# A change to a kernel

A Trainium2 kernel in raw Bass. Each change is traced through the code before it is run; then its result is given, and at the end why.

## The inputs

From the reference program:

~~~python
D_MODEL = 1024
BATCH = 1
SEQ = 512
DEPTH = 1
DEC_BATCH = 8
DEC_SEQ = 4
PAST_LEN = 2048
PAGE_SIZE = 128
HEAD_DIM = 64
H_SB = 8
H_DIL = 8
D_SB = H_SB * HEAD_DIM
D_DIL = H_DIL * HEAD_DIM
DIL_CONFIGS = ((128, 1), (512, 4), (2048, 16))
DIL_SPAN = 128
WIN_MAX = 2048
Q_BLOCK = 128
ROPE_THETA = 10000.0
SB_BIAS_INIT = -6.0
PEER_HEADS = 8
PEER_NKEYS = 128
PEER_N = PEER_NKEYS * PEER_NKEYS
PEER_DKEY = 256
PEER_TOPK = 16
PEER_TOKEN_BLOCK = 256
DN_ALPHA = (2.0 * DEPTH) ** 0.25
DN_BETA = (8.0 * DEPTH) ** -0.25
LN_EPS = 1e-5
kernel_name = 'hybrid_stickbreak_dilated_peer_step'
_drawn_inputs = setup_inputs
def setup_inputs(seed: int = 0) -> dict:
    key = jax.random.key(seed)
    ks = jax.random.split(key, 20)
    n_pages = PAST_LEN // PAGE_SIZE
    n_used = DEC_BATCH * n_pages
    n_pool = n_used + n_used // 4
    page_table = jax.random.permutation(ks[0], n_pool)[:n_used].reshape(DEC_BATCH, n_pages).astype(jnp.int32)
    n_buf = min(WIN_MAX, PAST_LEN)
    d_in = 3 * D_SB + 3 * D_DIL
    col_scale = jnp.concatenate([jnp.ones((2 * D_SB,)), jnp.full((D_SB,), DN_BETA),
                                 jnp.ones((2 * D_DIL,)), jnp.full((D_DIL,), DN_BETA)])
    w_in = jax.random.normal(ks[1], (D_MODEL, d_in), jnp.float32) * (D_MODEL ** -0.5) * col_scale[None, :]
    w_out = jax.random.normal(ks[2], (D_SB + D_DIL, D_MODEL), jnp.float32) * ((D_SB + D_DIL) ** -0.5) * DN_BETA
    return {
        'x_prompt': jax.random.normal(ks[3], (BATCH, SEQ, D_MODEL), jnp.float32),
        'x_sample': jax.random.normal(ks[4], (DEC_BATCH, DEC_SEQ, D_MODEL), jnp.float32),
        'cache_k_sb': jax.random.normal(ks[5], (n_pool, PAGE_SIZE, H_SB, HEAD_DIM), jnp.float32),
        'cache_v_sb': jax.random.normal(ks[6], (n_pool, PAGE_SIZE, H_SB, HEAD_DIM), jnp.float32) * DN_BETA,
        'page_table': page_table,
        'state_k_win': jax.random.normal(ks[7], (DEC_BATCH, n_buf, H_DIL, HEAD_DIM), jnp.float32),
        'state_v_win': jax.random.normal(ks[8], (DEC_BATCH, n_buf, H_DIL, HEAD_DIM), jnp.float32) * DN_BETA,
        'w_in': w_in,
        'w_out': w_out,
        'sb_logit_bias': SB_BIAS_INIT + 0.1 * jax.random.normal(ks[17], (H_SB,), jnp.float32),
        'ln1_g': 1.0 + 0.02 * jax.random.normal(ks[9], (D_MODEL,), jnp.float32),
        'ln1_b': 0.02 * jax.random.normal(ks[10], (D_MODEL,), jnp.float32),
        'peer_wq': jax.random.normal(ks[11], (D_MODEL, PEER_HEADS * PEER_DKEY), jnp.float32) * (D_MODEL ** -0.5),
        'peer_subkeys': jax.random.normal(ks[12], (2, PEER_NKEYS, PEER_DKEY // 2), jnp.float32) * ((PEER_DKEY // 2) ** -0.5),
        'peer_u': jax.random.normal(ks[13], (PEER_N, D_MODEL), jnp.float32) * (D_MODEL ** -0.5),
        'peer_v': jax.random.normal(ks[14], (PEER_N, D_MODEL), jnp.float32) * DN_BETA,
        'ln2_g': 1.0 + 0.02 * jax.random.normal(ks[15], (D_MODEL,), jnp.float32),
        'ln2_b': 0.02 * jax.random.normal(ks[16], (D_MODEL,), jnp.float32),
    }
def setup_inputs(seed=0):
    import zlib
    import numpy as np
    out = dict(_drawn_inputs(seed))
    spreads = {}
    factors = {'sb_logit_bias': 8.0, 'ln2_g': 2.86, 'ln2_b': 2.857}
    for name, (base, spread) in spreads.items():
        noise = np.random.default_rng([zlib.crc32(name.encode()), seed]).standard_normal(out[name].shape)
        drawn = base * np.exp(spread * noise) if base else spread * noise
        out[name] = jnp.asarray(drawn.astype(out[name].dtype))
    for name, factor in factors.items():
        out[name] = (out[name] * factor).astype(out[name].dtype)
    return out
~~~

## The kernel

This version passes the check below. Parts that the changes do not touch are left out, as marked.

~~~python
from contextlib import ExitStack
import numpy as np
import concourse.bass as bass
from concourse import mybir
F32 = mybir.dt.float32
F32R = mybir.dt.float32r
I32 = mybir.dt.int32
U32 = mybir.dt.uint32
ALU = mybir.AluOpType
ACT = mybir.ActivationFunctionType
AX_X = mybir.AxisListType.X
P = 128
D = 1024
KD = D // P
SEQ = 512
DB, DT = 8, 4
NS = DB * DT
N = SEQ + NS
NT = 5
NP = NT * P
H, HD = 8, 64
DH = H * HD
NPAIR = H // 2
PAGES = 16
# ... lines 25 to 33 left out
SCALE = HD ** -0.5
# ... lines 35 to 37 left out
LOWEST = -3.0e38
BANK = 512
# ... lines 40 to 42 left out
NG = NK // GI
NEAR = 4
FAR = 3
NW = NEAR + FAR
K_SLOTS = 8
# ... lines 48 to 54 stand in the diff
WQ_R = 2 * 2 * KD * 2 * P
def constants():
    r = np.arange(P)
    ident = np.eye(P, dtype=np.float32)
    tri = (r[:, None] >= r[None, :]).astype(np.float32)
# ... lines 60 to 65 left out
        for dil in DILS[1:]:
# ... lines 67 to 97 left out
class Steps:
    def __init__(self, eng, sem):
        self.eng, self.sem, self.base, self.n = eng, sem, 0, 0
    def do(self, ins):
        ins.then_inc(self.sem, 1)
        self.n += 1
    def wait(self, back=0):
        self.eng.wait_ge(self.sem, self.base + (self.n - back))
    def link(self, ins):
        self.do(ins)
        self.wait()
    def enter(self, i, per_turn):
        self.start, self.per_turn = self.n, per_turn
        self.base = i * per_turn
    def leave(self, turns):
        assert self.n - self.start == self.per_turn, (self.n - self.start, self.per_turn)
        self.base, self.n = 0, self.start + turns * self.per_turn
def build(nc, x_prompt, x_sample, cache_k_sb, cache_v_sb, page_table, state_k_win, state_v_win,
# ... lines 116 to 119 left out
    with ExitStack() as ctx:
# ... lines 121 to 125 left out
        def sem(name):
            if name not in made:
                made[name] = ctx.enter_context(nc.semaphore(name))
            return made[name]
# ... lines 130 to 146 left out
        def bank(b, n=1):
            return psum[:, b * BANK:(b + n) * BANK]
        x_nat = take(NT * D).rearrange("p (t d) -> p t d", t=NT)
        sq = take(5 * P)
        ident, tri, ones, diag, iota = (sq[:, i * P:(i + 1) * P] for i in range(5))
        small = take(384)
        o_t = take(KD * NP).rearrange("p (c n) -> p c n", c=KD)
# ... lines 154 to 156 left out
        v_n = {k: take(NT * DH).rearrange("p (t d) -> p t d", t=NT) for k in ("sb", "dil")}
        q_s = {k: take(H * NS).rearrange("p (h s) -> p h s", h=H) for k in ("sb", "dil")}
        k_s = {k: take(NPAIR * NS).rearrange("p (c s) -> p c s", c=NPAIR) for k in ("sb", "dil")}
# ... lines 160 to 169 left out
        def end_stage(eng):
            name = eng.engine
            stage[name] = stage.get(name, 0) + 1
            eng.drain().then_inc(over, 1)
            eng.wait_ge(over, 5 * stage[name])
# ... lines 175 to 178 left out
        def own_steps(eng, name):
            if name not in steps:
                steps[name] = Steps(eng, sem(f"{name}_step"))
# ... lines 182 to 200 left out
        def _(sp):
            sp.dma_start(x_nat[:, 0:4, :], x_rows).then_inc(sem("x_prompt_in"), 16)
            sp.wait_ge(sem("tail_cleared"), 1)
            sp.dma_start(x_nat[0:NS, 4, :], xs_rows).then_inc(sem("x_sample_in"), 16)
# ... lines 205 to 214 left out
        def _(pool):
            def rows_out(tile, prompt, sample, name, ready, value):
                pool.wait_ge(sem(ready), value)
                pool.dma_start(prompt, tile[:, 0:4, :]).then_inc(sem(f"{name}_out"), 16)
                if name in ("k_sb", "v_sb"):
                    pool.dma_start(sample, tile[0:NS, 4, :]).then_inc(sem(f"{name}_out"), 16)
# ... lines 221 to 235 left out
            pool.wait_ge(sem("k_dil_out"), (1 + DB) * 16)
        @part("pe")
        def _(pe):
# ... lines 239 to 252 left out
            def turn(c):
                if c < 2:
                    pe.wait_ge(sem("proj_copied"), 5 * c + 5)
                else:
                    pe.wait_ge(sem("roped"), c - 1)
                for t in range(NT):
                    v = 5 * c + t
                    if v >= 4:
                        pe.wait_ge(sem("qk_copied_dve"), v - 3)
                        if (v - 4) // 5 % 2 == 0:
                            pe.wait_ge(sem("q_copied_act"), 5 * ((v - 4) // 10) + (v - 4) % 5 + 1)
                    r = rows_of(t)
                    for pair in range(NPAIR):
                        last = pe.transpose(bank(4 + v % 4)[:, pair * P:pair * P + r],
                                            staged[c % 2][0:r, t, pair * P:(pair + 1) * P], ident[0:r, 0:r])
                    last.then_inc(sem("qk_ready"), 1)
# ... lines 269 to 282 left out
        def _(act):
# ... lines 284 to 292 left out
            def q_copy(c):
                kind = GROUPS[c].split("_")[1]
                for t in range(NT):
# ... lines 296 to 299 left out
                    act.activation(q_z[kind].rearrange("p (c e) n -> p c e n", e=2)[0:64, :, 0, t * P:t * P + r],
                                   src, ACT.Copy).then_inc(sem("q_copied_act"), 1)
# ... lines 302 to 313 left out
        def _(dve):
# ... lines 315 to 359 left out
            for kind in ("sb", "dil"):
                dve.tensor_copy(q_s[kind], q_z[kind][:, :, SEQ:N]).then_inc(sem("sample_apart"), 1)
                dve.tensor_copy(k_s[kind], k_t[kind][:, :, SEQ:N]).then_inc(sem("sample_apart"), 1)
# ... lines 363 to 380 left out
        bias = small[:, 0:8]
# ... lines 382 to 390 left out
        def _(pool):
            pool.wait_ge(sem("v_sb_out"), 2 * 16)
            pool.wait_ge(sem("v_dil_out"), (1 + DB) * 16)
        @part("pe")
        def _(pe):
            def scores(h):
                if h >= 1:
                    pe.wait_ge(sem("sb_logits"), h)
                for kb in range(KB):
                    r = region(kb)
                    pe.matmul(psum[:, r], lhsT=k_t["sb"][:, h // 2, kb * P:(kb + 1) * P],
                              rhs=q_z["sb"][:, h, kb * P:SEQ], start=True, stop=False)
                    last = pe.matmul(psum[:, r.start:r.start + P], lhsT=ident, rhs=diag, start=False, stop=True)
                last.then_inc(sem("sb_scores"), 1)
# ... lines 405 to 431 left out
        def _(act):
            st = own_steps(act, "act")
            def log_part(h):
# ... lines 435 to 440 left out
                act.activation(e, e, ACT.Ln, bias=1.0).then_inc(sem("sb_log"), 1)
            log_part(0)
            for h in range(H):
# ... lines 444 to 446 left out
                act.activation(sb_z[h % 2], sb_z[h % 2], ACT.Exp).then_inc(sem("sb_weights"), 1)
# ... lines 448 to 452 left out
        def _(dve):
            dve.wait_ge(sem("counts_in"), 2 * 16)
            def logits(h):
                dve.wait_ge(sem("sb_scores"), h + 1)
                if h >= 2:
                    dve.wait_ge(sem("sb_out"), h - 1)
                dve.tensor_scalar(sb_z[h % 2], psum[:, 0:WIDE], SCALE, bias[:, h:h + 1], ALU.mult, ALU.add)\
                    .then_inc(sem("sb_logits"), 1)
# ... lines 461 to 486 left out
        def _(pe):
            def scores(h):
                if h >= 1:
                    pe.wait_ge(sem("dl_logits"), 4 * h)
                for qb in range(KB):
                    last = pe.matmul(bank(qb)[:, 0:(qb + 1) * P], lhsT=q_z["dil"][:, h, qb * P:(qb + 1) * P],
                                     rhs=k_t["dil"][:, h // 2, 0:(qb + 1) * P], start=True, stop=True)
                last.then_inc(sem("dl_scores"), 1)
# ... lines 495 to 515 left out
        def _(act):
            def exps(h):
                act.wait_ge(sem("dl_neg"), h + 1)
                for qb in range(KB):
                    a = PT_AT[qb] * P
                    x = dl_p[h % 2][:, a:a + (qb + 1) * P]
                    act.activation(x, x, ACT.Exp, bias=dl_neg[h % 2][:, qb:qb + 1],
                                   accum_out=dl_sum[h % 2][:, qb:qb + 1]).then_inc(sem("dl_exp"), 1)
            exps(0)
            for h in range(H):
# ... lines 526 to 530 left out
                act.activation(dl_t[h % 2], bank(4, 3)[:, 0:WIDE], ACT.Copy).then_inc(sem("dl_turned"), 1)
        @part("dve")
        def _(dve):
            dve.wait_ge(sem("counts_in"), 2 * 16)
            def logits(h):
                dve.wait_ge(sem("dl_scores"), h + 1)
                if h >= 2:
                    dve.wait_ge(sem("dl_turn"), h - 1)
                for qb in range(KB):
                    a, w = PT_AT[qb] * P, (qb + 1) * P
                    dve.tensor_tensor_reduce(out=dl_p[h % 2][:, a:a + w], in0=bank(qb)[:, 0:w], in1=counts[:, qb, 0:w],
                                             scale=SCALE, scalar=LOWEST, op0=ALU.add, op1=ALU.max,
                                             accum_out=dl_max[h % 2][:, qb:qb + 1]).then_inc(sem("dl_logits"), 1)
                dve.wait_ge(sem("dl_logits"), 4 * h + 4)
                dve.tensor_scalar(dl_neg[h % 2], dl_max[h % 2], -1.0, None, ALU.mult).then_inc(sem("dl_neg"), 1)
            logits(0)
            for h in range(H):
# ... lines 548 to 550 left out
                dve.reciprocal(dl_inv[h % 2], dl_sum[h % 2]).then_inc(sem("dl_inverse"), 1)
# ... lines 552 to 558 left out
        def _(pe):
            pe.wait_ge(sem("dl_out_scaled"), H)
# ... lines 561 to 570 left out
        def _(act):
            for u in range(8):
                t, half = u // 2, u % 2
                act.wait_ge(sem("o_t_ready"), u + 1)
                act.activation(o_t[:, 4 * half:4 * half + 4, t * P:(t + 1) * P],
                               bank(u % 4).rearrange("p (c n) -> p c n", c=4), ACT.Copy).then_inc(sem("o_t_copied"), 1)
        for engine in programs:
            programs[engine].append(end_stage)
# ... lines 579 to 585 stand in the diff
        at_r = [0]
        def take_s(cols):
            at_r[0] += cols
            return parts_tensor[:, at_r[0] - cols:at_r[0]]
        k_page = [take(DH) for _ in range(K_SLOTS)]
        v_page = [take(DH) for _ in range(V_SLOTS)]
        ss_e, ss_p, ss_c = (take(SW) for _ in range(3))
        ss_z = take(SW + HT)
        new_z, new_e, new_p = (take(DB * HT) for _ in range(3))
        mask_sb = take(DB * HT)
        k_turned = [take(DH).rearrange("p (c n) -> p c n", c=NPAIR) for _ in range(2)]
# ... lines 597 to 603 stand in the diff
        cache_k = cache_k_sb.rearrange("g p h d -> g p (h d)")
        cache_v = cache_v_sb.rearrange("g p h d -> g p (h d)")
        def by_b(a):
            return a.rearrange("p (b n) -> p b n", b=DB)
        def over_sequences(eng, turn, st=None, per_turn=0):
            turn(0, True, False)
            with eng.Fori(0, DB - 1) as i:
                if st:
                    st.enter(i, per_turn)
                turn(i + 1, True, True)
                if st:
# ... lines 615 to 621 stand in the diff
            def load(b, j, cache, to, free, name):
                g = PAGES * b + j
                page = sp.value_load(pages_sb[0:1, bass.ds(g, 1)], min_val=0, max_val=N_POOL - 1)
                sp.wait_ge(sem(free), g + 1)
                sp.dma_start(to[j % len(to)], cache[bass.ds(page, 1)].rearrange("o p c -> (o p) c"))\
# ... lines 627 to 629 left out
            def values(b, j):
                load(b, j, cache_v, v_page, "page_v_low", "v_page")
            def turn(b, pages, before):
                for s in range(PAGES):
                    if s < PAGES - K_SLOTS and pages:
                        keys(b, K_SLOTS + s)
# ... lines 636 to 642 stand in the diff
            for j in range(K_SLOTS):
                keys(0, j)
            turn(0, True, False)
            with sp.Fori(0, DB - 2) as i:
                turn(i + 1, True, True)
            turn(DB - 1, True, True)
            turn(DB, False, True)
        @part("pe")
# ... lines 651 to 657 stand in the diff
                last = pe.matmul(out[:, :, pair * 8:(pair + 1) * 8].rearrange("p b (e t) -> p b e t", e=2),
                                 lhsT=k_s["sb"][:, pair, :],
                                 rhs=q_s["sb"][:, 2 * pair:2 * pair + 2, :].rearrange("p e (b t) -> p b e t", t=DT),
                                 start=True, stop=True)
            last.then_inc(sem("new_scores"), 1)
            pe.wait_ge(sem("new_softplus"), 1)
            pe.matmul(bank(7)[:, 0:DB * HT], lhsT=tri, rhs=new_p, start=True, stop=True).then_inc(sem("new_sums"), 1)
            def turn_page(b, j):
                pe.wait_ge(sem(f"k_page_{j % K_SLOTS}"), 32 * b + 16 * (j // K_SLOTS) + 16)
                pe.wait_ge(sem("page_copied"), PAGES * b + j + 1)
# ... lines 668 to 671 left out
            def score(b, j):
                if j == 0:
                    pe.wait_ge(sem("seq_logits"), 2 * b + 1)
                pe.wait_ge(sem("page_copied"), PAGES * b + j + 3)
# ... lines 676 to 680 left out
            def sums(b):
# ... lines 682 to 684 left out
                pe.matmul(bank(4).rearrange("p (j n) -> p j n", j=PAGES), lhsT=ones,
                          rhs=by_b(new_p)[:, bass.ds(b, 1), :].to_broadcast([P, PAGES, HT]),
                          start=False, stop=True).then_inc(sem("seq_sums"), 1)
            def weigh(b, j):
                if j == 0:
                    pe.wait_ge(sem("weights_low"), b + 1)
                    pe.wait_ge(sem("seq_rows"), b + 1)
                if j < PAGES:
# ... lines 693 to 699 stand in the diff
                last.then_inc(sem("values_used" if j < PAGES else "seq_out"), 1)
            def turn_out(b):
                pe.wait_ge(sem("seq_rows"), b + 2)
                pe.wait_ge(sem("seq_stored"), 2 * b + 1)
                for pair in range(NPAIR):
                    last = pe.transpose(bank(6)[:, pair * P:(pair + 1) * P], pv_rows[:, pair * P:(pair + 1) * P], ident)
                last.then_inc(sem("seq_turned"), 1)
            def turn(b, pages, before):
                for s in range(PAGES):
                    if pages:
                        turn_page(b, s)
                        if s >= 1:
                            score(b, s - 1)
                    if before:
                        if s == SUMS_AT:
                            sums(b - 1)
                        for j in values_at(s):
                            weigh(b - 1, j)
                if before:
                    weigh(b - 1, PAGES)
                if pages:
                    score(b, PAGES - 1)
                if before:
                    turn_out(b - 1)
            over_sequences(pe, turn)
        @part("act")
        def _(act):
            st = own_steps(act, "act")
            act.drain().then_inc(sem("page_copied"), 2)
            act.activation(v_new_r[:, 0, :], v_n["sb"][:, 4, :], ACT.Copy).then_inc(sem("new_v_high"), 1)
# ... lines 730 to 732 left out
            act.activation(new_e[0:NS], new_e[0:NS], ACT.Ln, bias=1.0).then_inc(sem("new_log"), 1)
            act.wait_ge(sem("new_exponents"), 1)
            act.activation(new_z[0:NS], new_z[0:NS], ACT.Exp).then_inc(sem("new_weights"), 1)
            def turn(b, pages, before):
                for s in range(PAGES):
                    if pages:
                        act.wait_ge(sem("page_scored"), PAGES * b + s + 1)
                        act.wait_ge(sem("page_turned"), PAGES * b + s + 1 + K_SLOTS)
                        act.activation(k_turned[s % 2], bank(s % 2).rearrange("p (c n) -> p c n", c=NPAIR), ACT.Copy)\
                            .then_inc(sem("page_copied"), 1)
                    if not before:
                        continue
                    if s == 0:
                        act.wait_ge(sem("seq_logits"), 2 * b + 1)
                        st.do(act.activation(ss_e, ss_z[:, 0:SW], ACT.Abs))
                    if s == 1:
                        st.wait()
                        st.do(act.activation(ss_e, ss_e, ACT.Exp, scale=-1.0))
                    if s == 2:
                        st.wait()
                        act.activation(ss_e, ss_e, ACT.Ln, bias=1.0).then_inc(sem("seq_log"), 1)
                    if s == EXP_AT:
                        act.wait_ge(sem("seq_exponents"), b)
                        st.do(act.activation(ss_z[:, 0:SW], ss_z[:, 0:SW], ACT.Exp))
                        act.wait_ge(sem("seq_out"), b)
# ... lines 758 to 767 stand in the diff
            st = own_steps(dve, "dve")
            st.link(dve.tensor_copy(bias_ht, bias.rearrange("p (h o) -> p h o", o=1).to_broadcast([P, H, DT])))
            st.do(dve.memset(new_z, 0.0))
            st.do(dve.memset(new_p, 0.0))
            flat_bias = small[:, 8:40]
            dve.wait_ge(sem("mask_in"), 16)
            st.wait()
# ... lines 775 to 778 left out
            dve.tensor_tensor(v_new_r[:, 1, :], v_n["sb"][:, 4, :], v_new_r[:, 0, :], ALU.subtract).then_inc(sem("new_v_low"), 1)
# ... lines 780 to 789 left out
            dve.drain().then_inc(sem("page_v_low"), V_SLOTS)
            dve.drain().then_inc(sem("seq_logits"), 1)
            dve.drain().then_inc(sem("seq_rows"), 1)
            dve.drain().then_inc(sem("seq_stored"), 1)
            def logits(b):
                dve.wait_ge(sem("page_scored"), PAGES * b + PAGES + 2)
                dve.scalar_tensor_tensor(ss_z[:, 0:SW].rearrange("p (j n) -> p j n", j=PAGES),
                                         bank(2).rearrange("p (j n) -> p j n", j=PAGES), SCALE,
                                         flat_bias.rearrange("p (o n) -> p o n", o=1).to_broadcast([P, PAGES, HT]),
                                         ALU.mult, ALU.add).then_inc(sem("seq_logits"), 1)
                dve.tensor_scalar(ss_z[:, SW:SW + HT], by_b(new_z)[:, bass.ds(b, 1), :].rearrange("p o n -> p (o n)"),
                                  1.0, None, ALU.mult).then_inc(sem("seq_logits"), 1)
            def turn(b, pages, before):
                for s in range(PAGES):
                    if not before:
                        continue
                    if s == 3:
# ... lines 807 to 811 left out
                        for step in (2, 4, 8):
                            w = SW - step * HT
                            ins = dve.tensor_tensor(ss_c[:, 0:w], ss_c[:, 0:w], ss_c[:, step * HT:SW], ALU.add)
                            if step < 8:
                                st.link(ins)
                            else:
                                ins.then_inc(sem("seq_suffix"), 1)
                    if s == SUMS_AT:
                        dve.wait_ge(sem("seq_sums"), b)
                        dve.tensor_tensor(ss_z[:, 0:SW], ss_z[:, 0:SW], bank(4), ALU.subtract).then_inc(sem("seq_exponents"), 1)
                    if s == EXP_AT:
# ... lines 823 to 831 stand in the diff
                    dve.tensor_copy(pv_rows[0:2 * HT], bank(5)[0:2 * HT, :]).then_inc(sem("seq_rows"), 1)
                if pages:
                    logits(b)
                if before:
                    dve.wait_ge(sem("seq_turned"), b)
                    cols = pv_cols.rearrange("p (c n) -> p c n", c=NPAIR)
                    st.link(dve.tensor_copy(pv_cols[:, 0:NPAIR * 2 * HT].rearrange("p (c n) -> p c n", c=NPAIR),
                                            bank(6).rearrange("p (c n) -> p c n", c=NPAIR)[:, :, 0:2 * HT]))
                    for e in range(2):
                        r = slice(64 * e, 64 * e + 64)
                        dve.tensor_tensor(o_t[r, 0:4, bass.ds((b - 1) * DT + SEQ, DT)], cols[r, :, e * DT:(e + 1) * DT],
                                          cols[r, :, HT + e * DT:HT + (e + 1) * DT], ALU.add).then_inc(sem("seq_stored"), 1)
# ... lines 844 to 846 left out
        KEYS_IN, VALUES_IN = 16 * DB * PAGES // K_SLOTS, 16 * DB * PAGES // V_SLOTS
        WK = NW * P
        work_era.close()
        take_in(work_era, "windows", ALL_COLUMNS - SAMPLE)
        kw = [take(NW * DH).rearrange("p (m c) -> p m c", m=NW) for _ in range(2)]
        vw = [take(NW * DH).rearrange("p (m c) -> p m c", m=NW) for _ in range(2)]
        kw_t = take(NPAIR * WK).rearrange("p (c n) -> p c n", c=NPAIR)
        q_b = take(NPAIR * HT).rearrange("p (c n) -> p c n", c=NPAIR)
        dw_p = take(WK + NS)
        dw_t = take((NW + 1) * HT).rearrange("p (m n) -> p m n", m=NW + 1)
        window_sb = take(WK)
# ... lines 858 to 863 stand in the diff
        def _(sp):
            sp.dma_start(window_sb[0:HT, :], count_window).then_inc(sem("window_in"), 16)
            sp.dma_start(fresh_sb[0:HT, :], count_fresh).then_inc(sem("window_in"), 16)
            with sp.Fori(0, DB // 2) as i:
                for s in range(2):
                    b = 2 * i + s
                    for x, to, name in ((0, kw, "k"), (1, vw, "v")):
                        sp.wait_ge(sem("kw_turned" if name == "k" else "dw_out"), b + 1)
# ... lines 872 to 874 left out
                        for m in range(FAR):
                            sp.dma_start(to[s][:, NEAR + m, :],
                                         far_rows[x][bass.ds(b, 1), m, :, 0:DT, :].rearrange("o g s c -> (o g) s c"))\
                                .then_inc(sem(f"{name}_page_{s}"), 16)
        @part("pe")
        def _(pe):
# ... lines 881 to 921 stand in the diff
                pool.wait_ge(sem("dw_scores"), b + 1)
                pool.tensor_copy(q_b, q_wide[:, :, bass.ds(b, 1), :].rearrange("p c o n -> p (c o) n"))\
                    .then_inc(sem("q_b_ready"), 1)
# ... lines 925 to 944 stand in the diff
            st.do(dve.memset(dw_p, 0.0))
            st.link(dve.memset(dw_t, 0.0))
            turned = bank(6, 2).rearrange("p (m n) -> p m n", m=NW + 1)
            dve.drain().then_inc(sem("kw_copied_1"), 1)
# ... lines 949 to 989 stand in the diff
        work_era.close()
        era.close()
        h1_r = ctx.enter_context(nc.sbuf_tensor("h1_parts", [P, H1_R], F32R))[:, :]\
            .rearrange("p (s k n) -> p s k n", s=2, k=KD)
        open_era("peer", ALL_COLUMNS - KEPT - H1_R - WQ_R)
# ... lines 995 to 1001 left out
        def layer_norm(dve, st, x, g, b, count, r=P):
            for half in range(2):
                st.do(dve.bn_stats(stats[0:r, half, :], x[:, half * 512:(half + 1) * 512]))
            st.wait()
# ... lines 1006 to 1010 left out
            dve.tensor_tensor(x, x, b[0:r], ALU.add).then_inc(sem("normed"), 1)
# ... lines 1012 to 1017 left out
        def _(pe):
            pe.wait_ge(sem("w_out_in"), 16)
            def turn(t):
                pe.wait_ge(sem("normed"), t + 1)
                for half in range(2):
                    u = 2 * t + half
                    if u >= 4:
                        pe.wait_ge(sem("h1_low"), u - 3)
                    for k in range(4):
                        last = pe.transpose(bank(4 + u % 4)[:, k * P:(k + 1) * P],
                                            x_nat[:, t, (4 * half + k) * P:(4 * half + k + 1) * P], ident)
                    last.then_inc(sem("h1_t_ready"), 1)
# ... lines 1030 to 1041 left out
        def _(act):
            act.wait_ge(sem("eps_set"), 1)
            for t in range(NT):
                act.wait_ge(sem("variance"), t + 1)
                act.activation(deviation, mean_var[:, 1:2], ACT.Sqrt, bias=eps).then_inc(sem("deviation"), 1)
                for half in range(2):
                    u = 2 * t + half
                    act.wait_ge(sem("h1_t_ready"), u + 1)
                    act.activation(h1_r[:, 0, 4 * half:4 * half + 4, t * P:(t + 1) * P],
                                   bank(4 + u % 4).rearrange("p (k n) -> p k n", k=4), ACT.Copy).then_inc(sem("h1_high"), 1)
        @part("dve")
        def _(dve):
# ... lines 1054 to 1056 left out
            def low(t):
                for half in range(2):
# ... lines 1059 to 1061 left out
                    dve.tensor_tensor(h1_r[:, 1, ks, t * P:(t + 1) * P], bank(4 + u % 4).rearrange("p (k n) -> p k n", k=4),
                                      h1_r[:, 0, ks, t * P:(t + 1) * P], ALU.subtract).then_inc(sem("h1_low"), 1)
# ... lines 1064 to 1129 left out
        def _(act):
            def high(g):
# ... lines 1132 to 1134 left out
                act.activation(wq_r[g % 2][:, 0], wq_sb[g % 2], ACT.Copy).then_inc(sem("wq_high"), 1)
# ... lines 1136 to 1148 left out
        def _(dve):
            dve.wait_ge(sem("subkeys_turn"), 1)
            dve.tensor_copy(keys_t, bank(4)[:, 0:2 * P].rearrange("p (c n) -> p c n", c=2)).then_inc(sem("subkeys_turned"), 1)
            def low(g):
                dve.wait_ge(sem("wq_high"), g + 1)
                dve.tensor_tensor(wq_r[g % 2][:, 1], wq_sb[g % 2], wq_r[g % 2][:, 0], ALU.subtract).then_inc(sem("wq_low"), 1)
# ... lines 1155 to 1182 left out
        def top16(dve, st, values, rest, out, index, n):
            for c in range(n):
                st.do(dve.max(out[:, c, 0:8], values[:, c, :]))
            for c in range(n):
                st.wait(n - 1)
# ... lines 1188 to 1190 left out
            for c in range(n):
                st.wait(n - 1)
                st.do(dve.max(out[:, c, 8:16], rest[:, c, :]))
            for c in range(n):
                st.wait(n - 1)
                st.do(dve.max_index(index[:, c, 8:16], out[:, c, 8:16], rest[:, c, :]))
            st.wait()
        @part("act")
        def _(act):
            for t in range(NT):
                act.wait_ge(sem("best_less"), t + 1)
                act.activation(gate_e, gate_e, ACT.Exp).then_inc(sem("gate_exp"), 1)
# ... lines 1203 to 1215 left out
        def _(dve):
            st = own_steps(dve, "dve")
            grid = [PH, TK, TK]
            for t in range(NT):
# ... lines 1220 to 1227 left out
                dve.tensor_tensor(gate_e.rearrange("p (h k) -> p h k", h=PH), best,
                                  best[:, :, 0:1].to_broadcast([P, PH, TK]), ALU.subtract).then_inc(sem("best_less"), 1)
# ... lines 1230 to 1234 left out
                st.wait()
# ... lines 1236 to 1270 left out
        def _(sp):
            def store(c, s, i):
                sp.wait_ge(sem("table_copied"), 4 * c + 8)
                sp.dma_start(gates_dram[bass.ds(c, 1)].rearrange("o p n -> (o p) n"),
                             table[s].rearrange("p i n -> p (i n)")).then_inc(sem(f"table_out_{s}"), 16)
# ... lines 1276 to 1373 left out
        def _(pe):
# ... lines 1375 to 1377 left out
            def turn(g, s, blk):
                x = GI * g + blk
                pe.wait_ge(sem(f"u_in_{blk}"), 16 * g + 16)
                pe.wait_ge(sem("u_low"), 2 * x + 2)
                for k in range(KD):
                    last = pe.transpose(bank(2 * blk, 2)[:, k * P:(k + 1) * P], u_sb[blk][:, k * P:(k + 1) * P], ident)
                last.then_inc(sem("u_turned"), 1)
# ... lines 1385 to 1463 left out
        def _(dve):
# ... lines 1465 to 1491 left out
            def add(g, ks):
# ... lines 1493 to 1593 left out
~~~

## The check

Each version is built for the chip and then run in the instruction-level simulator with its race detector on. The run must end, and the outputs must be finite and agree with the reference within bounds. A version can fail by a data race, a semaphore race, a deadlock, NaN or inf, wrong values, a read of memory that it has not written, or a refusal by the build. The simulator fills memory that was never written with NaN and refuses most reads of bytes that still belong to an earlier tile.

## Change 1, to the kernel above

~~~diff
--- before.py
+++ after.py
@@ -48,7 +48,7 @@
 ALL_COLUMNS = 50176
 KEPT = 2 * NT * D + 5 * P + 384
 ATTENTION = 2 * NT * DH + 2 * (H + NPAIR) * NS + NPAIR * DB * NS
-SAMPLE_R = 3 * 2 * DH + 2 * (PAGES + 1) * H * DT
+SAMPLE_R = 5 * 2 * DH + 2 * (PAGES + 1) * H * DT
 H1_R = 2 * KD * NP
 PARTS = ((0, 0), (0, 1), (1, 0))
 EXPERT_R = 2 * (GI * D + 2 * GI * D + 2 * GI * N)
@@ -579,7 +579,7 @@
         HT = H * DT
         SW = PAGES * HT
         SUMS_AT, EXP_AT, PV_AT = 5, 6, 8
-        V_SLOTS = 4
+        V_SLOTS, V_PARTS = 4, 4
         work_era.close()
         take_in(work_era, "sample", ALL_COLUMNS - SAMPLE - SAMPLE_R)
         parts_tensor = work_era.enter_context(nc.sbuf_tensor("sample_parts", [P, SAMPLE_R], F32R))
@@ -597,7 +597,7 @@
         pv_rows = take(DH)
         PV_N = 2 * HT + 8
         pv_cols = take(NPAIR * PV_N)
-        v_parts = [take_s(2 * DH).rearrange("p (x c) -> p x c", x=2) for _ in range(2)]
+        v_parts = [take_s(2 * DH).rearrange("p (x c) -> p x c", x=2) for _ in range(V_PARTS)]
         v_new_r = take_s(2 * DH).rearrange("p (x c) -> p x c", x=2)
         w_r = take_s(2 * (SW + HT)).rearrange("p (j x n) -> p j x n", j=PAGES + 1, x=2)
         z_pages = ss_z.rearrange("p (j n) -> p j n", j=PAGES + 1)
@@ -615,7 +615,7 @@
                     st.leave(DB - 1)
             turn(DB, False, True)
         def values_at(step):
-            return range(2 * (step - PV_AT), 2 * (step - PV_AT) + 2) if step >= PV_AT else ()
+            return range(2 * (step - PV_AT), 2 * (step - PV_AT) + 2) if PV_AT <= step < PAGES else ()
         @part("sp")
         def _(sp):
             sp.dma_start(mask_sb[0:NS, :], mask_new).then_inc(sem("mask_in"), 16)
@@ -636,7 +636,7 @@
                     if s >= PAGES - K_SLOTS and pages and not (isinstance(b, int) and b == DB - 1):
                         keys(b + 1, s - (PAGES - K_SLOTS))
                     if before:
-                        for j in range(V_SLOTS) if s == 0 else values_at(s):
+                        for j in range(V_SLOTS) if s == 0 else values_at(s + 1):
                             v = j if s == 0 else j + V_SLOTS
                             if v < PAGES:
                                 values(b - 1, v)
@@ -651,7 +651,7 @@
         def _(pe):
             pe.drain().then_inc(sem("page_turned"), K_SLOTS)
             pe.drain().then_inc(sem("page_scored"), 2)
-            pe.drain().then_inc(sem("values_used"), 2)
+            pe.drain().then_inc(sem("values_used"), V_PARTS)
             pe.drain().then_inc(sem("seq_out"), 1)
             out = by_b(bank(6)[0:NS, 0:DB * HT])
             for pair in range(NPAIR):
@@ -693,7 +693,7 @@
                     pe.wait_ge(sem("page_v_low"), PAGES * b + j + V_SLOTS + 1)
                 else:
                     pe.wait_ge(sem("new_v_low"), 1)
-                v = v_parts[j % 2] if j < PAGES else v_new_r
+                v = v_parts[j % V_PARTS] if j < PAGES else v_new_r
                 for x in range(2):
                     last = pe.matmul(bank(5)[0:2 * HT, :], lhsT=w_r[:, j].rearrange("p x n -> p (x n)"), rhs=v[:, x, :],
                                      start=(j == 0 and x == 0), stop=(j == PAGES and x == 1))
@@ -758,10 +758,10 @@
                         st.wait()
                         act.activation(w_r[:, :, 0, :], z_pages, ACT.Copy)\
                             .then_inc(sem("weights_high"), 1)
-                    for j in values_at(s):
+                    for j in values_at(s + 1):
                         act.wait_ge(sem("values_used"), PAGES * (b - 1) + j + 1)
                         act.wait_ge(sem(f"v_page_{j % V_SLOTS}"), 16 * PAGES // V_SLOTS * (b - 1) + 16 * (j // V_SLOTS) + 16)
-                        act.activation(v_parts[j % 2][:, 0], v_page[j % V_SLOTS], ACT.Copy).then_inc(sem("page_v_high"), 1)
+                        act.activation(v_parts[j % V_PARTS][:, 0], v_page[j % V_SLOTS], ACT.Copy).then_inc(sem("page_v_high"), 1)
             over_sequences(act, turn, st, 3)
         @part("dve")
         def _(dve):
@@ -823,9 +823,9 @@
                         dve.wait_ge(sem("weights_high"), b)
                         dve.tensor_tensor(w_r[:, :, 1, :], z_pages, w_r[:, :, 0, :], ALU.subtract)\
                             .then_inc(sem("weights_low"), 1)
-                    for j in values_at(s):
+                    for j in values_at(s + 1):
                         dve.wait_ge(sem("page_v_high"), PAGES * (b - 1) + j + 1)
-                        dve.tensor_tensor(v_parts[j % 2][:, 1], v_page[j % V_SLOTS], v_parts[j % 2][:, 0], ALU.subtract)\
+                        dve.tensor_tensor(v_parts[j % V_PARTS][:, 1], v_page[j % V_SLOTS], v_parts[j % V_PARTS][:, 0], ALU.subtract)\
                             .then_inc(sem("page_v_low"), 1)
                 if before:
                     dve.wait_ge(sem("seq_out"), b + 1)
@@ -858,6 +858,16 @@
         fresh_sb = take(DB * NS)
         dw_max, dw_top, dw_sum, dw_inv = (small[0:HT, 128 + 4 * i:129 + 4 * i] for i in range(4))
         dw_max2 = small[0:HT, 129:130]
+        def over_windows(eng, turn, st=None, per_turn=0):
+            turn(0, 0, 0, False)
+            with eng.Fori(0, DB // 2 - 1) as i:
+                if st:
+                    st.enter(i, per_turn)
+                turn(2 * i + 1, 1, i, True)
+                turn(2 * i + 2, 0, i + 1, True)
+                if st:
+                    st.leave(DB // 2 - 1)
+            turn(DB - 1, 1, DB // 2 - 1, True)
         near_rows = [a.rearrange("b (m p) h d -> b p m (h d)", p=P) for a in (state_k_win, state_v_win)]
         far_rows = [a.rearrange("b (m g s) h d -> b m g s (h d)", g=32, s=16) for a in (state_k_win, state_v_win)]
         @part("sp")
@@ -881,41 +891,48 @@
             pe.drain().then_inc(sem("kw_turned"), 2)
             pe.drain().then_inc(sem("dw_out"), 2)
             pe.drain().then_inc(sem("dw_scores"), 1)
-            with pe.Fori(0, DB // 2) as i:
-                for s in range(2):
-                    b = 2 * i + s
-                    pe.wait_ge(sem(f"k_page_{s}"), KEYS_IN + 64 * i + 64)
-                    for m in range(NW):
-                        pe.wait_ge(sem(f"kw_copied_{m % 2}"), (4 - m % 2) * b + m // 2 + 1)
-                        for pair in range(NPAIR):
-                            last = pe.transpose(bank(m % 2)[:, pair * P:(pair + 1) * P],
-                                                kw[s][:, m, pair * P:(pair + 1) * P], ident)
-                        last.then_inc(sem("kw_turned" if m == NW - 1 else "kw_turn"), 1)
-                    pe.wait_ge(sem("kw_copied_0"), 4 * b + 5)
-                    pe.wait_ge(sem("kw_copied_1"), 3 * b + 4)
-                    pe.wait_ge(sem("q_b_ready"), b + 1)
-                    pe.wait_ge(sem("dw_logits"), 2 * b + 2)
-                    for a, w in ((0, BANK), (BANK, WK - BANK), (WK, NS)):
-                        for pair in range(NPAIR):
-                            rhs = kw_t[:, pair, a:a + w] if a < WK else k_s["dil"][:, pair, :]
-                            last = pe.matmul(bank(2, 2)[0:HT, a:a + w], lhsT=q_b[:, pair, :], rhs=rhs,
-                                             start=(pair == 0), stop=(pair == NPAIR - 1))
-                    last.then_inc(sem("dw_scores"), 1)
-                    pe.wait_ge(sem("dw_scaled"), b + 1)
-                    for m in range(NW + 1):
-                        w = P if m < NW else NS
-                        last = pe.transpose(bank(6, 2)[0:w, m * P:(m + 1) * P], dw_p[:, m * P:m * P + w], ident)
-                    last.then_inc(sem("dw_turn"), 1)
-                    pe.wait_ge(sem("dw_turned"), b + 1)
-                    pe.wait_ge(sem(f"v_page_{s}"), VALUES_IN + 64 * i + 64)
-                    pe.wait_ge(sem("dw_stored"), 2 * b + 1)
-                    for m in range(NW + 1):
-                        v = vw[s][:, m, :] if m < NW else v_n["dil"][:, 4, :]
-                        for pair in range(NPAIR):
-                            last = pe.matmul(bank(5)[:, pair * 8:pair * 8 + 8], lhsT=v[:, pair * P:(pair + 1) * P],
-                                             rhs=dw_t[:, m, pair * 8:pair * 8 + 8],
-                                             start=(m == 0 and pair == 0), stop=(m == NW), skip_group_check=True)
-                    last.then_inc(sem("dw_out"), 1)
+            def turn_keys(b, s, i):
+                pe.wait_ge(sem(f"k_page_{s}"), KEYS_IN + 64 * i + 64)
+                for m in range(NW):
+                    pe.wait_ge(sem(f"kw_copied_{m % 2}"), (4 - m % 2) * b + m // 2 + 1)
+                    for pair in range(NPAIR):
+                        last = pe.transpose(bank(m % 2)[:, pair * P:(pair + 1) * P],
+                                            kw[s][:, m, pair * P:(pair + 1) * P], ident)
+                    last.then_inc(sem("kw_turned" if m == NW - 1 else "kw_turn"), 1)
+            def scores(b):
+                pe.wait_ge(sem("kw_copied_0"), 4 * b + 5)
+                pe.wait_ge(sem("kw_copied_1"), 3 * b + 4)
+                pe.wait_ge(sem("q_b_ready"), b + 1)
+                pe.wait_ge(sem("dw_logits"), 2 * b + 2)
+                for a, w in ((0, BANK), (BANK, WK - BANK), (WK, NS)):
+                    for pair in range(NPAIR):
+                        rhs = kw_t[:, pair, a:a + w] if a < WK else k_s["dil"][:, pair, :]
+                        last = pe.matmul(bank(2, 2)[0:HT, a:a + w], lhsT=q_b[:, pair, :], rhs=rhs,
+                                         start=(pair == 0), stop=(pair == NPAIR - 1))
+                last.then_inc(sem("dw_scores"), 1)
+            def weigh(b, s, i):
+                pe.wait_ge(sem("dw_scaled"), b + 1)
+                for m in range(NW + 1):
+                    w = P if m < NW else NS
+                    last = pe.transpose(bank(6, 2)[0:w, m * P:(m + 1) * P], dw_p[:, m * P:m * P + w], ident)
+                last.then_inc(sem("dw_turn"), 1)
+                pe.wait_ge(sem("dw_turned"), b + 1)
+                pe.wait_ge(sem(f"v_page_{s}"), VALUES_IN + 64 * i + 64)
+                pe.wait_ge(sem("dw_stored"), 2 * b + 1)
+                for m in range(NW + 1):
+                    v = vw[s][:, m, :] if m < NW else v_n["dil"][:, 4, :]
+                    for pair in range(NPAIR):
+                        last = pe.matmul(bank(5)[:, pair * 8:pair * 8 + 8], lhsT=v[:, pair * P:(pair + 1) * P],
+                                         rhs=dw_t[:, m, pair * 8:pair * 8 + 8],
+                                         start=(m == 0 and pair == 0), stop=(m == NW), skip_group_check=True)
+                last.then_inc(sem("dw_out"), 1)
+            def turn(b, s, i, before):
+                turn_keys(b, s, i)
+                scores(b)
+                if before:
+                    weigh(b - 1, 1 - s, i if s == 1 else i - 1)
+            over_windows(pe, turn)
+            weigh(DB - 1, 1, DB // 2 - 1)
         @part("pool")
         def _(pool):
             with pool.Fori(0, DB) as b:
@@ -925,20 +942,19 @@
         @part("act")
         def _(act):
             act.drain().then_inc(sem("kw_copied_0"), 1)
-            with act.Fori(0, DB // 2) as i:
-                for s in range(2):
-                    b = 2 * i + s
-                    act.wait_ge(sem("dw_scores"), b + 1)
-                    for m in range(0, NW, 2):
-                        if m < NW - 1:
-                            act.wait_ge(sem("kw_turn"), (NW - 1) * b + m + 1)
-                        else:
-                            act.wait_ge(sem("kw_turned"), b + 3)
-                        act.activation(kw_t[:, :, m * P:(m + 1) * P], bank(0).rearrange("p (c n) -> p c n", c=NPAIR),
-                                       ACT.Copy).then_inc(sem("kw_copied_0"), 1)
-                    act.wait_ge(sem("dw_top"), b + 1)
-                    act.activation(dw_p[0:HT], dw_p[0:HT], ACT.Exp, bias=dw_top, accum_out=dw_sum)\
-                        .then_inc(sem("dw_exp"), 1)
+            def turn(b, s, i, before):
+                act.wait_ge(sem("dw_scores"), b + 1)
+                for m in range(0, NW, 2):
+                    if m < NW - 1:
+                        act.wait_ge(sem("kw_turn"), (NW - 1) * b + m + 1)
+                    else:
+                        act.wait_ge(sem("kw_turned"), b + 3)
+                    act.activation(kw_t[:, :, m * P:(m + 1) * P], bank(0).rearrange("p (c n) -> p c n", c=NPAIR),
+                                   ACT.Copy).then_inc(sem("kw_copied_0"), 1)
+                act.wait_ge(sem("dw_top"), b + 1)
+                act.activation(dw_p[0:HT], dw_p[0:HT], ACT.Exp, bias=dw_top, accum_out=dw_sum)\
+                    .then_inc(sem("dw_exp"), 1)
+            over_windows(act, turn)
         @part("dve")
         def _(dve):
             st = own_steps(dve, "dve")
@@ -949,41 +965,51 @@
             dve.drain().then_inc(sem("dw_logits"), 2)
             dve.drain().then_inc(sem("dw_stored"), 1)
             dve.wait_ge(sem("window_in"), 2 * 16)
-            with dve.Fori(0, DB // 2) as i:
-                st.enter(i, 6)
-                for s in range(2):
-                    b = 2 * i + s
-                    for m in range(1, NW, 2):
-                        dve.wait_ge(sem("kw_turn"), (NW - 1) * b + m + 1)
-                        dve.tensor_copy(kw_t[:, :, m * P:(m + 1) * P], bank(1).rearrange("p (c n) -> p c n", c=NPAIR))\
-                            .then_inc(sem("kw_copied_1"), 1)
-                    dve.wait_ge(sem("dw_scores"), b + 2)
-                    st.do(dve.tensor_tensor(dw_p[0:HT, WK:WK + NS], bank(2, 2)[0:HT, WK:WK + NS],
-                                              fresh_sb[0:HT, bass.ds(b * NS, NS)], ALU.add))
-                    dve.tensor_tensor_reduce(out=dw_p[0:HT, 0:WK], in0=bank(2, 2)[0:HT, 0:WK], in1=window_sb[0:HT],
-                                             scale=SCALE, scalar=LOWEST, op0=ALU.add, op1=ALU.max, accum_out=dw_max)\
-                        .then_inc(sem("dw_logits"), 1)
-                    st.wait()
-                    dve.tensor_scalar(dw_p[0:HT, WK:WK + NS], dw_p[0:HT, WK:WK + NS], SCALE, None, ALU.mult)\
-                        .then_inc(sem("dw_logits"), 1)
-                    dve.wait_ge(sem("dw_logits"), 2 * b + 4)
-                    st.link(dve.tensor_reduce(dw_max2, dw_p[0:HT, WK:WK + NS], AX_X, ALU.max))
-                    st.link(dve.tensor_tensor(dw_top, dw_max, dw_max2, ALU.max))
-                    dve.tensor_scalar(dw_top, dw_top, -1.0, None, ALU.mult).then_inc(sem("dw_top"), 1)
-                    dve.wait_ge(sem("dw_exp"), b + 1)
-                    dve.reciprocal(dw_inv, dw_sum).then_inc(sem("dw_inverse"), 1)
-                    dve.wait_ge(sem("dw_inverse"), b + 1)
-                    dve.tensor_scalar(dw_p[0:HT], dw_p[0:HT], dw_inv, None, ALU.mult).then_inc(sem("dw_scaled"), 1)
-                    dve.wait_ge(sem("dw_turn"), b + 1)
-                    dve.tensor_copy(dw_t[:, 0:NW, :], turned[:, 0:NW, 0:HT])
-                    dve.tensor_copy(dw_t[0:NS, NW, :], turned[0:NS, NW, 0:HT]).then_inc(sem("dw_turned"), 1)
-                    dve.wait_ge(sem("dw_out"), b + 3)
-                    out = bank(5)[:, 0:HT].rearrange("p (c n) -> p c n", c=NPAIR)
-                    for e in range(2):
-                        r = slice(64 * e, 64 * e + 64)
-                        dve.tensor_scalar(o_t[r, 4:8, bass.ds(b * DT + SEQ, DT)], out[r, :, e * DT:(e + 1) * DT],
-                                          1.0, None, ALU.mult).then_inc(sem("dw_stored"), 1)
-                st.leave(DB // 2)
+            def normalise(b):
+                dve.wait_ge(sem("dw_exp"), b + 1)
+                dve.reciprocal(dw_inv, dw_sum).then_inc(sem("dw_inverse"), 1)
+                dve.wait_ge(sem("dw_inverse"), b + 1)
+                dve.tensor_scalar(dw_p[0:HT], dw_p[0:HT], dw_inv, None, ALU.mult).then_inc(sem("dw_scaled"), 1)
+            def copy_turned(b):
+                dve.wait_ge(sem("dw_turn"), b + 1)
+                dve.tensor_copy(dw_t[:, 0:NW, :], turned[:, 0:NW, 0:HT])
+                dve.tensor_copy(dw_t[0:NS, NW, :], turned[0:NS, NW, 0:HT]).then_inc(sem("dw_turned"), 1)
+            def logits(b):
+                dve.wait_ge(sem("dw_scores"), b + 2)
+                st.do(dve.tensor_tensor(dw_p[0:HT, WK:WK + NS], bank(2, 2)[0:HT, WK:WK + NS],
+                                        fresh_sb[0:HT, bass.ds(b * NS, NS)], ALU.add))
+                dve.tensor_tensor_reduce(out=dw_p[0:HT, 0:WK], in0=bank(2, 2)[0:HT, 0:WK], in1=window_sb[0:HT],
+                                         scale=SCALE, scalar=LOWEST, op0=ALU.add, op1=ALU.max, accum_out=dw_max)\
+                    .then_inc(sem("dw_logits"), 1)
+                st.wait()
+                dve.tensor_scalar(dw_p[0:HT, WK:WK + NS], dw_p[0:HT, WK:WK + NS], SCALE, None, ALU.mult)\
+                    .then_inc(sem("dw_logits"), 1)
+                dve.wait_ge(sem("dw_logits"), 2 * b + 4)
+                st.link(dve.tensor_reduce(dw_max2, dw_p[0:HT, WK:WK + NS], AX_X, ALU.max))
+                st.link(dve.tensor_tensor(dw_top, dw_max, dw_max2, ALU.max))
+                dve.tensor_scalar(dw_top, dw_top, -1.0, None, ALU.mult).then_inc(sem("dw_top"), 1)
+            def store(b):
+                dve.wait_ge(sem("dw_out"), b + 3)
+                out = bank(5)[:, 0:HT].rearrange("p (c n) -> p c n", c=NPAIR)
+                for e in range(2):
+                    r = slice(64 * e, 64 * e + 64)
+                    dve.tensor_scalar(o_t[r, 4:8, bass.ds(b * DT + SEQ, DT)], out[r, :, e * DT:(e + 1) * DT],
+                                      1.0, None, ALU.mult).then_inc(sem("dw_stored"), 1)
+            def turn(b, s, i, before):
+                for m in range(1, NW, 2):
+                    dve.wait_ge(sem("kw_turn"), (NW - 1) * b + m + 1)
+                    dve.tensor_copy(kw_t[:, :, m * P:(m + 1) * P], bank(1).rearrange("p (c n) -> p c n", c=NPAIR))\
+                        .then_inc(sem("kw_copied_1"), 1)
+                if before:
+                    normalise(b - 1)
+                    copy_turned(b - 1)
+                logits(b)
+                if before:
+                    store(b - 1)
+            over_windows(dve, turn, st, 6)
+            normalise(DB - 1)
+            copy_turned(DB - 1)
+            store(DB - 1)
             dve.memset(o_t[:, :, N:NP], 0.0).then_inc(sem("pad_cleared"), 1)
         for engine in programs:
             programs[engine].append(end_stage)
~~~

### Trace

1. Hunks in order.
 - `SAMPLE_R`: 3 to 5 pairs of `2 * DH` columns.
 - `V_PARTS = 4`; `v_parts` goes from two tiles to four.
 - `values_at` is cut off at `step < PAGES`.
 - sp, act and dve call `values_at(s + 1)`; pe keeps `values_at(s)`.
 - The initial count of `values_used` goes from 2 to 4; `weigh`, act and dve index `j % V_PARTS`.
 - New `over_windows`, which peels turn 0 and turn 7 and loops over 1..6.
 - Window pe: split into `turn_keys`, `scores`, `weigh`, the last one a turn late. Banks 0-3, 5, 6-7.
 - Window act: same body, new driver.
 - Window dve: `normalise`, `copy_turned`, `logits`, `store`, with three of them for b-1. `dw_p`, `dw_t`, `dw_*` columns, `o_t`.

2. Space. `take_s` users: four `v_parts` of 1024, `v_new_r` 1024, `w_r` 2*544 = 1088, together 6208. `SAMPLE_R` = 5*1024 + 2*17*32 = 6208, an exact fit. The sample era loses 2048 columns. Its printed takes are about 11 thousand columns, against 50176 less `SAMPLE` (definition left out) less 6208. `KEPT + ATTENTION` is 18176, so a shortage is not indicated, though the exact total cannot be formed.

3. Page ranges. For act and dve, `values_at(s + 1)` is non-empty for s = 7..14 and yields j = 0,1 up to 14,15; s = 15 asks for step 16, empty by the new bound. pe at s = 8..15 yields 0..15. All 16 pages are produced and used once. sp at s = 7..12 gives v = 4..15, and s = 13,14 exceed 15 and are skipped. At s == 0 it loads 0..3. Each page is loaded once.

4. Can a part tile be overwritten while pe reads it? act waits `values_used >= 16(b-1)+j+1`, with 4 given at the start: that means 16(b-1)+j-3 weighs are done, page j-4 included, the former user of slot j%4 (16 is a multiple of 4, so sequences join cleanly). For j = 0 of the next sequence that is page 12. dve writes half 1 only after `page_v_high`, which act raises after that wait. pe waits `page_v_low >= 16b+j+5`, with 4 given at the start: page j's low part is done. That wait closes the read.

5. Does the earlier production make a cycle? Take turn b.
 - s = 7: act needs page 7 turned (pe s = 7) and v pages 0,1, loaded by sp at s = 0. dve follows with low 0,1, after its `weights_low` at s = 6.
 - sp s = 7: `keys(b,15)` needs page 7 turned; `values(4)` needs `page_v_low >= 16(b-1)+5`, which is low of page 0. Met.
 - act s = 9: copy needs page 9 turned and page 7 scored (pe s = 8); j = 4,5 need weighs of pages 0,1, which pe does at s = 8 from dve s = 7. Loads 4,5 come from sp s = 7. Met.
 - sp s = 8: `keys(b+1,0)` needs page 8 turned, then values 6,7 need lows 2,3 from dve s = 8. act uses 6,7 at s = 10.
 - act s = 14: j = 15 needs page 11 weighed (pe s = 13), which needs the low part from dve s = 12. pe s = 13 needs act copies only through page 12. No back edge.
 - Turn 8 (`pages` false): the value waits remain, same chain; turn 0 has none.
 The `v_page` slot is freed by `page_v_low`, after act's read through `page_v_high`. Per-turn act steps are still Abs, Exp, Exp = 3.

6. `over_windows` numbering: turn(0,0,0), then i = 0..2 gives (1,1,0),(2,0,1),(3,1,1),(4,0,2),(5,1,2),(6,0,3), then (7,1,3). So b = 2i+s in every call. `weigh(b - 1, 1 - s, i if s == 1 else i - 1)`: at (1,1,0) it is (0,0,0); at (2,0,1) it is (1,1,0); at (7,1,3) it is (6,0,3); the tail is (7,1,3). Correct. dve steps: `logits` makes one `do` and two `link`, 3 a turn, 6 a loop trip, matching `per_turn` 6; `leave(3)` adds 18.

7. Is `kw_t` overwritten while `scores(b-1)` reads? act has `dw_scores >= b+1`, with one given: scores(b-1) done. dve's turn b starts without such a wait, but its `logits(b-1)` already waited `dw_scores >= b+1`. Ordered. `q_b` is held by pool's own `dw_scores` wait.

8. Banks. Banks 0/1: `kw_copied_0 >= 4b+m//2+1` with one given means the prior copy is done; likewise bank 1 with 3b. Banks 2,3: `scores(b)` waits `dw_logits >= 2b+2`, two given, so both logits instructions of b-1, including the PSUM reads, are done: the `tensor_tensor` by `st.wait()` ahead of the second increment. Bank 5: `weigh(b-1)` waits `dw_stored >= 2(b-1)+1`, so `store(b-2)` finished, in dve turn b-1. Banks 6,7: transposes of `weigh(b-1)` follow pe's earlier wait on `dw_turned` for b-2. The first of dve's two copies carries no increment; the Trainium skill's PSUM page calls the VectorE queue strict FIFO, and the second copy's increment follows it.

9. `dw_p`, now shared between two turns. dve turn b: `normalise(b-1)` waits `dw_exp >= b`, scales, raises `dw_scaled`; `copy_turned(b-1)` waits `dw_turn >= b`, raised after pe's transposes read all of `dw_p`; only then does `logits(b)` write. pe's last transpose completes last, since the Trainium skill's TensorE page has matmuls finish in program order. act's `Exp(b)` waits `dw_top >= b+1`, after all logits writes (`dw_logits >= 2b+4`). Clean.

10. Small columns: `dw_top` is rewritten after `dw_exp >= b`, so act's bias read is over. `dw_sum` is rewritten by Exp(b), behind `dw_top`, hence after the reciprocal, on which dve waited by `dw_inverse`. `dw_inv` is rewritten in turn b+1 after `dw_turn` proved the scaling complete. `dw_t`: `copy_turned(b-1)` comes after `store(b-2)`, which waited `dw_out >= b+1`, so weigh(b-2) no longer reads it.

11. Cycle in the windows? pe turn b: keys, `scores(b)` (needs act and dve copies b, `logits(b-1)`), then `weigh(b-1)` needs `dw_scaled`, given by dve after act's Exp(b-1), which sits before act's copies of b. dve waits `dw_turn` after its copies and scaling, then `logits(b)` needs `dw_scores >= b+2`, already issued before weigh. act then gets `dw_top`. `store(b-1)` needs `dw_out >= b+2`: weigh(b-1), whose `dw_turned` and `dw_stored` are behind dve. sp: v load of b = 2 needs `dw_out >= 3`, weigh(0), in pe turn 1; keys 2 were issued before that wait, keys 3 after it. pe turn 3 is later than turn 1. v load 3 waits for weigh(1), in turn 2, whose keys are in. No cycle. The tails use b = 7: `dw_exp >= 8`, `dw_out >= 10` = 2 + 8. Met.

12. Slot `vw[s]` lives a turn longer, yet its reload waits `dw_out >= b+1`, meaning weigh(b-2), the same slot's last reader; `v_page_s` therefore has one load set in flight and its full count is unambiguous.

13. Integer arguments in place of loop values meet `bass.ds`, as `over_sequences` already does with 0 and `DB`. No operand changes engine or memory.

14. Weighing: no fault was found. The riskiest new access is `logits(b)` writing `dw_p` while `weigh(b-1)` may still transpose it; `dve.wait_ge(sem("dw_turn"), b + 1)` in `copy_turned` closes it. Remaining doubt lies in the left-out lines and the sample-era space. The forecast is a pass.

Verdict before the run: it passes the check (chance of passing: 90 in 100).

### Result

The version passed the check.

## Why change 1 passed

A near version deadlocked:

~~~text
DeadlockException: Deadlock detected!
simulate(): machine quiescent with 7 timeline(s) still parked — deadlock:
  Core 0: SP waits for PE, PE waits for DVE, DVE waits for ACT, ACT waits for SP.
  The program has branches, so an instruction said to be still to come may never run.
  Core 0: SP is stuck at I-11112 (FusedRegOps, just before kernel.py:626): page_turned (Sem112) is 40 and must be >= 41. PE I-3127 (Matmult, kernel.py:669) adds 1 on each pass of its loop, and PE is stuck in that loop at I-11314; 15 more instructions would add to it.
[cut]
~~~

From that version to this one:

~~~diff
--- before.py
+++ after.py
@@ -616,5 +616,5 @@
             turn(DB, False, True)
         def values_at(step):
-            return range(2 * (step - PV_AT), 2 * (step - PV_AT) + 2) if step >= PV_AT else ()
+            return range(2 * (step - PV_AT), 2 * (step - PV_AT) + 2) if PV_AT <= step < PAGES else ()
         @part("sp")
         def _(sp):
@@ -637,5 +637,5 @@
                         keys(b + 1, s - (PAGES - K_SLOTS))
                     if before:
-                        for j in range(V_SLOTS) if s == 0 else values_at(s):
+                        for j in range(V_SLOTS) if s == 0 else values_at(s + 1):
                             v = j if s == 0 else j + V_SLOTS
                             if v < PAGES:
~~~

It could most easily have broken where act and dve now ask for `values_at(s + 1)`. At s = 15 that is step 16, and without an upper bound it returns pages 16 and 17, which a sequence does not have. `if PV_AT <= step < PAGES else ()` makes it empty.

The near version lacked that bound, and its message fits. In turn 1 act at s = 15 takes j = 16 and waits for `v_page_0` at 16*4 + 16 = 80. The sixteen loads of sequence 0 bring it only to 64, and the next load into that slot is sp's `values(1, 0)`, in turn 2. There sp first runs `keys(2, 8)`, which needs `page_turned` 41. The count is 40: 8 given plus the 32 pages of turns 0 and 1. Likely pe is still in turn 1 at `turn_out(0)`, waiting for `seq_rows`, which dve raises only after its own j = 16 wait on `page_v_high`. That gives sp, pe, dve, act, sp.

sp's shift to `values_at(s + 1)` gives loads a step of lead; by the code the bound alone breaks this cycle (not run). The rule comes from the code: page indices must stay below 16.

The trace in hindsight. The forecast was right. Step 3 decided it: it ran the shifted call to s = 15 and closed it with the new bound, one of the two lines that separate this version from the deadlocked one. Step 5 then showed that the earlier production makes no cycle; its waits recount correctly. Step 14 ranked the `dw_p` rewrite as riskiest; `dw_turn` does order it. Step 2 rested on left-out lines, since `SAMPLE` is not printed; the passing run settles that the space suffices. Step 8's order between the two `dw_t` copies leans on a queue being FIFO; the run settles nothing about the chip there.

To carry over. When producers are moved one step ahead by shifting a step-to-page function's argument, run the last step of the loop and check that no page past the end is requested, since its wait can only be met by the next sequence's loads.
